# A change to a kernel

A Trainium2 kernel in Tile. Each change is traced through the code before it is run; then its result is given, and at the end why.

## The inputs

From the reference program:

~~~python
D_MODEL = 1024
BATCH = 1
SEQ = 1024
DEPTH = 1
D_MIX = D_MODEL
D_ATTN = D_MIX // 2
D_POOL = D_MIX - D_ATTN
HEAD_DIM = 64
N_Q_HEADS = D_ATTN // HEAD_DIM
N_KV_HEADS = 2
Q_PER_KV = N_Q_HEADS // N_KV_HEADS
D_KV = N_KV_HEADS * HEAD_DIM
WINDOW = 128
BLOCK = 128
N_BUCKETS = 32
MAX_DISTANCE = 128
POOL_WINDOWS = (2, 4, 8, 16)
N_POOL_GROUPS = len(POOL_WINDOWS)
POOL_GROUP = D_POOL // N_POOL_GROUPS
D_IN = 2 * D_ATTN + 2 * D_KV + 2 * D_POOL
EPS = 1e-6
NEG = -1e30
CHUNK = 64
N_PREV_CHUNKS = 8
BAND_CHUNKS = N_PREV_CHUNKS + 1
N_HEADS = 16
D_ATTN_2 = N_HEADS * HEAD_DIM
D_CONV = D_MODEL
CONV_WIDTH = 3
MAX_REL = 256
D_FF = 4 * D_MODEL
N_BRANCHES = 2
NEG_INF = -1e30
_drawn_inputs = setup_inputs
def setup_inputs(seed=0):
    out = dict(first_inputs(seed))
    for name, value in second_inputs(seed + 1).items():
        if name != "x":
            out[name + "_2"] = value
    return out
def setup_inputs(seed=0):
    import zlib
    import numpy as np
    out = dict(_drawn_inputs(seed))
    spreads = {}
    factors = {'attn_sink': 8.0,
     'q_norm_g_2': 8.0,
     'k_norm_g_2': 8.0,
     'rel_bias_2': 3.345,
     'conv_b_2': 7.381,
     'b_gate_2': 8.0}
    for name, (base, spread) in spreads.items():
        noise = np.random.default_rng([zlib.crc32(name.encode()), seed]).standard_normal(out[name].shape)
        drawn = base * np.exp(spread * noise) if base else spread * noise
        out[name] = __import__('jax').numpy.asarray(drawn.astype(out[name].dtype))
    for name, factor in factors.items():
        out[name] = (out[name] * factor).astype(out[name].dtype)
    return out
~~~

## The kernel

This version passes the check below. Parts that the changes do not touch are left out, as marked.

~~~python
import heapq
import math
from collections import deque
from contextlib import ExitStack
import numpy as np
import concourse.bass as bass
import concourse.tile as tile
from concourse import mybir
from concourse.masks import make_identity
F16 = mybir.dt.float16
F32 = mybir.dt.float32
AF = mybir.ActivationFunctionType
ALU = mybir.AluOpType
AX = mybir.AxisListType
P = 128
S = 1024
D = 1024
# ... lines 18 to 21 left out
SA = 16.0
SW = 256.0
SC = 128.0
IP = 1.0 / (SA * SW)
L1 = 512
L2 = 768
def pieces(n, step=512):
    return [(a, min(a + step, n)) for a in range(0, n, step)]
class Feeder:
    def __init__(self):
        self.q = deque()
        self.pace = 1e9
        self.acc = 0.0
# ... lines 35 to 42 left out
    def spread(self, window):
        self.pace = window / max(1, len(self.q))
    def flush(self):
        while self.q:
            self.q.popleft()()
        self.acc = 0.0
class Later:
    def __init__(self):
        self.q = []
        self.n = 0
        self.now = 0.0
    def after(self, ns, f):
        self.n += 1
        heapq.heappush(self.q, (self.now + ns, self.n, f))
# ... lines 57 to 60 left out
    def flush(self):
        while self.q:
            t, _, f = heapq.heappop(self.q)
            self.now = max(self.now, t)
            f()
def body(ctx, tc, ins, out):
    nc = tc.nc
    uid = [0]
    def nm(s):
        uid[0] += 1
        return f"{s}_{uid[0]}"
    def act(o, i, func=AF.Copy, **kw):
        return nc.scalar.activation(out=o, in_=i, func=func, **kw)
    def stt(o, a, s, b, op0=ALU.mult, op1=ALU.mult):
        return nc.vector.scalar_tensor_tensor(out=o, in0=a, scalar=s, in1=b, op0=op0, op1=op1)
    def vtt(o, a, b, op):
        return nc.vector.tensor_tensor(out=o, in0=a, in1=b, op=op)
    def ptt(o, a, b, op):
        return nc.gpsimd.tensor_tensor(out=o, in0=a, in1=b, op=op)
    def pts(o, a, s1, op0=ALU.mult, s2=None, op1=None):
        kw = dict(scalar2=s2, op1=op1) if op1 is not None else dict(scalar2=None)
        return nc.gpsimd.tensor_scalar(out=o, in0=a, scalar1=s1, op0=op0, **kw)
    ctx.enter_context(tc.manual_schedule())
    def pool(name, bufs=1, space=None, stack=ctx):
        kw = {} if space is None else dict(space=space)
        return stack.enter_context(tc.tile_pool(name=name, bufs=bufs, **kw))
    const = pool("const")
    wpool = pool("wts")
    xnp = pool("xnp")
# ... lines 90 to 92 left out
    def psg():
        return psum.tile([P, 512], F32, tag="g", name=nm("psg"), bufs=4)
    cur = {}
    def phase(stack, name, tw, tb, sw=0, sb=0):
        pl = pool("ps" + name, space=bass.MemoryType.PSUM, stack=stack)
        cur.update(pool=pl, t=(tw, tb), s=(sw, sb))
    def ps(kind):
        w, b = cur[kind]
        return cur["pool"].tile([P, w], F32, tag=kind, name=nm("ps" + kind), bufs=b)
    def pst():
        return ps("t")
    free = deque(range(16))
    owner = {}
    def salloc(shape, dt, name):
        if not free:
            raise RuntimeError(name + str([t.name for _, t in owner.values()]))
        i = free.popleft()
        t = slotp.tile(shape, dt, tag=f"sl{i}", name=nm(name))
        owner[id(t)] = (i, t)
        return t
    def sfree(*ts):
        for t in ts:
            i, _ = owner.pop(id(t))
            free.append(i)
    FA = Feeder()
    FB = Feeder()
    LT = Later()
    def tick(ns):
# ... lines 121 to 158 stand in the diff
        def dma(self):
            if not self.dq:
# ... lines 161 to 207 stand in the diff
        v = wview(w)
        pr = []
        for k in range(ks):
            wh, wl = v[0][:, k, c:c + P], v[1][:, k, c:c + P]
            pr += [(wh, a.rhs(0, k, half)), (wh, a.rhs(1, k, half)), (wl, a.rhs(0, k, half))]
        o = psg()
        gemm(o, pr)
        return o
    def tm(o, w, a, i, c=0, n=256, wn=256):
        v = wview(w, wn)
        pr = []
        for k in range(8):
# ... lines 220 to 231 stand in the diff
        wo_tiles[u] = salloc([P, 2, 2048], F16, "wo")
        return wo_tiles[u]
    unit_c(W1, 512)
    unit_c(W1, 768)
    unit_c(W1, 0)
    unit_c(W1, 1024)
    unit_c(W1, 256)
    unit_c(W1, 1280)
    unit_c(W1, 1536)
    unit_c(W1, 1792)
    unit_c(W1, 2048)
    for r in range(2):
        for c in range(2):
            unit_r(ins["w_out"][0], r * 512, c * 512, wo_dst)
# ... lines 246 to 268 stand in the diff
    make_identity(nc, ident)
    mhalf = const.tile([P, 8], F32, name="mhalf")
    nc.gpsimd.memset(mhalf, -0.5)
    def rstd_of(ssum, scale, name, mul=None):
        n = ssum.shape[-1]
        v = stats.tile([P, n], F32, tag=f"rs{n}", name=nm(name), bufs=4)
        pts(v, ssum, scale, ALU.mult, EPS, ALU.add)
        ptt(v, v, mhalf[:, 0:n], ALU.pow)
        if mul is not None:
            pts(v, v, mul)
        return v
    stats = pool("stats")
    small = {}
    def colload(name, src, n):
        t = const.tile([P, n], F32, name=name)
        nc.scalar.dma_start(out=t, in_=src)
        small[name] = t
        return t
    def norm_tile(sc, xt, g, dst, i, pre=None):
        junk = sc.tile([P, D], F32, tag="junk", name=nm("junk"), bufs=1)
        ss = stats.tile([P, 1], F32, tag="ss1", name=nm("ss"), bufs=4)
        act(junk, xt, AF.Square, accum_out=ss)
        r = rstd_of(ss, 1.0 / D, "rn")
        xn = xnp.tile([P, D], F32, tag="xn", name=nm("xn"), bufs=2)
        stt(xn, xt, r, g)
        def fin():
            t = pst()
# ... lines 296 to 303 stand in the diff
        nc.scalar.dma_start(out=t, in_=src.partition_broadcast(P))
        return t
    h = Act("h")
    with ExitStack() as st0:
        s0 = pool("s0", stack=st0)
        phase(st0, "0", 1024, 2)
        xts = []
        def xload(i):
            t = s0.tile([P, D], F32, tag="x", name=nm("x"), bufs=3)
            nc.sync.dma_start(out=t, in_=ins["x"][0, i * P:(i + 1) * P, :])
            return t
        xts = [xload(0)]
        gpre = bcast(s0, "gpre", ins["pre_norm_g"][0])
        ws.dma()
        ws.dma()
        xts.append(xload(1))
        xts.append(xload(2))
        negsink = const.tile([P, 8], F32, name="negsink")
# ... lines 322 to 328 stand in the diff
        pwst = s0.tile([P, 4, P], F32, name="pwst")
        nc.sync.dma_start(out=pwst, in_=ins["pool_w"][0].rearrange("g c d -> c g d"))
        oneh = s0.tile([32, L1], F32, name="oneh")
        nc.sync.dma_start(out=oneh, in_=ins["c_onehot"])
        rb1 = s0.tile([32, 8], F32, name="rb1")
        nc.sync.dma_start(out=rb1, in_=ins["rel_bias"])
        msk = s0.tile([8, L1], F32, name="msk")
        nc.sync.dma_start(out=msk, in_=ins["c_mask"].partition_broadcast(8))
        v2 = s0.tile([16, L2], F32, name="v2")
        nc.sync.dma_start(out=v2, in_=ins["c_rb2"])
        d1 = dram.tile([8, L1], F32, name="d1")
        d2 = dram.tile([16, L2], F32, name="d2")
        sk1 = dram.tile([8, P, L1 + 1], F32, name="sk1")
        sk2 = dram.tile([16, P, L2 + 1], F32, name="sk2")
        kk = salloc([P, 2, 2, S], F16, "kk")
        vv = salloc([P, 2, NT, P], F16, "vv")
        wkv = None
        fin = None
        vbank = []
        def v_tile(i):
            if i % 4 == 0:
                vbank.append(psg())
            o = vbank[-1]
            tm(o[:, (i % 4) * P:(i % 4 + 1) * P], wkv, h, i, c=128, n=128)
            if i % 4 == 3:
                b = i // 4
                split(vv[:, 0, b * 4:b * 4 + 4, :], vv[:, 1, b * 4:b * 4 + 4, :],
                      o.rearrange("p (i n) -> p i n", i=4), SA * IP)
        for i in range(NT + 2):
            nf = None
            if i < NT:
                nf = norm_tile(s0, xts[i], gpre, h, i)
                if i + 3 < NT:
                    xts.append(xload(i + 3))
            if fin is not None:
                fin()
            fin = nf
# ... lines 366 to 369 left out
            if i == 3:
# ... lines 371 to 376 left out
                v1 = s0.tile([8, L1], F32, name="v1")
# ... lines 378 to 384 left out
        pw = xnp.tile([P, 2, 4, P], F16, tag="xn", name="pw", bufs=2)
        split(pw[:, 0], pw[:, 1], pwst, SW)
        sk2_todo = deque(range(16))
        def sk2_step():
            if sk2_todo:
                hh = sk2_todo.popleft()
                nc.sync.dma_start(out=sk2[hh, :, 0:L2], in_=d2[hh].partition_broadcast(P))
    def toep(t, sk, hh, L, n):
        row = sk[hh].rearrange("a b -> (a b)")
        src = row[0:P * L].rearrange("(a b) -> a b", b=L)[:, 127:127 + n]
        nc.sync.dma_start(out=t, in_=src)
    x1d = dram.tile([S, D], F32, name="x1d")
    class Attn:
        def __init__(self, pools, blk):
            self.sc = pools
            self.blk = blk
            self.nk = 384 if blk == 1 else 640
            self.base = 1 if blk == 1 else 4
            self.ns = 4 if blk == 1 else 6
            self.last = None
            self.pend = deque()
            self.pv = deque()
            self.T = {}
            self.PT = {}
            self.todo = set()
            self.mask = {}
            self.bank = None
# ... lines 412 to 415 left out
            t = self.sc.tile([P, n], F32, tag="T", name=nm("T"), bufs=4)
# ... lines 417 to 439 left out
        def slot(self, it):
            self.norm_prev()
            if it is not None:
                hh, i, q, k, kl, rows = it["h"], it["i"], it["q"], it["k"], it["kl"], it["rows"]
# ... lines 444 to 447 left out
                c0 = (lo - (i - self.base)) * P
# ... lines 449 to 459 left out
            if it is not None:
                pt = self.sc.tile([P, 1 + self.nk], F32, tag="P", name=nm("P"), bufs=4)
                it["P"] = pt
                st = stats.tile([P, 2], F32, tag="st", name=nm("st"), bufs=6)
# ... lines 464 to 470 left out
                nc.vector.tensor_tensor_reduce(out=z, in0=pss[:, 0:n], in1=self.T[hh][:, c0:c0 + n],
                                               scale=-1.0 / SC, scalar=init, op0=ALU.add, op1=ALU.min,
# ... lines 473 to 486 left out
                nc.tensor.transpose(t[:, a * P:(a + 1) * P], it["P"][:, 1 + a * P:1 + (a + 1) * P], ident)
# ... lines 488 to 519 left out
        def flush(self):
            while self.last is not None or self.pend or self.pv:
                self.slot(None)
    with ExitStack() as st1:
        s1 = pool("s1", stack=st1)
        phase(st1, "1", 512, 2, 512, 2)
        mix = Act("mix")
        at = Attn(s1, 1)
# ... lines 528 to 532 left out
        for half in range(2):
# ... lines 534 to 541 left out
        def silu_unit(dst):
            w = ws.get()
            plan()
            for f in range(2):
                for half in range(2):
                    o = fm(w, f * P, h, half)
                    th = s1.tile([P, 512], F32, tag="th", name=nm("th"), bufs=1)
# ... lines 549 to 579 left out
        def push_attn(a, items):
            def step(it):
                def f():
                    if it["i"] == 1:
                        nh = it["h"] + 2
                        if nh < (8 if a.blk == 1 else 16):
                            a.load_T(nh)
                    a.slot(it)
                return f
# ... lines 589 to 607 left out
        def pool_group(u, gi, y):
            wdw = 2 << gi
            left, right = wdw // 2, wdw - 1 - wdw // 2
            steps = []
            lo, hi = 8, 8 + S
            src = u
            for lev in range(gi + 1):
                nxt = s1.tile([P, S + 16], F32, tag=f"pl{lev % 2}", name=nm("pl"), bufs=1)
# ... lines 616 to 621 left out
                src = nxt
            m = s1.tile([P, S + 16], F32, tag=f"pl{(gi + 1) % 2}", name=nm("plm"), bufs=1)
            def fin():
                ptt(src[:, 8:8 + left], src[:, 8:8 + left], edge[:, gi, 0:left], ALU.mult)
                if right:
                    ptt(src[:, 8 + S - right:8 + S], src[:, 8 + S - right:8 + S], edge[:, gi, 8:8 + right], ALU.mult)
                stt(m[:, 8:8 + S], src[:, 8:8 + S], 1.0 / wdw, u[:, 8:8 + S], ALU.mult, ALU.subtract)
            steps.append(fin)
            steps.append(lambda: split(y[:, 0, :], y[:, 1, :], m[:, 8:8 + S], SA))
            for j, f in enumerate(steps):
                LT.after(400 + 1300 * j, f)
        def pool_out(gi, y, sg):
            for half in range(2):
                o = psg()
                c = slice(half * 512, half * 512 + 512)
                gemm(o, [(pw[:, 0, gi, :], y[:, 0, c]), (pw[:, 0, gi, :], y[:, 1, c]), (pw[:, 1, gi, :], y[:, 0, c])])
                m = s1.tile([P, 512], F32, tag="m", name=nm("m"), bufs=1)
                stt(m, o, psc[:, gi:gi + 1], sg[:, c])
                act(mix.rhs(0, 4 + gi, half), m)
                vtt(mix.rhs(1, 4 + gi, half), m, mix.rhs(0, 4 + gi, half), ALU.subtract)
        ups = s1.tile([P, S + 16], F32, name="ups")
        nc.gpsimd.memset(ups[:, 0:8], 0.0)
        nc.gpsimd.memset(ups[:, 8 + S:16 + S], 0.0)
        ys = []
        sgps = []
        for pr in range(2):
            w = ws.get()
            plan()
            y = salloc([P, 2, 2, S], F16, f"y{pr}")
            ys.append(y)
            for f in range(2):
                gi = pr * 2 + f
                for half in range(2):
                    o = fm(w, f * P, h, half)
                    act(ups[:, 8 + half * 512:8 + half * 512 + 512], o, scale=IP)
                pool_group(ups, gi, y[:, f])
                for _ in range(4):
                    sk2_step()
        for pr in range(2):
            sgp = salloc([P, 2, S], F32, f"sgp{pr}")
            sgps.append(sgp)
            w = ws.get()
            if pr == 0:
                plan()
# ... lines 666 to 672 stand in the diff
                    th = s1.tile([P, 512], F32, tag="th", name=nm("th"), bufs=1)
                    act(th, o, AF.Tanh, scale=0.5 * IP)
                    stt(sgp[:, f, half * 512:half * 512 + 512], th, 1.0, o, ALU.add, ALU.mult)
                LT.after(2000, lambda gi=pr * 2 + f, y=ys[pr][:, f], sg=sgp[:, f, :]: pool_out(gi, y, sg))
        FB.flush()
        LT.flush()
        sfree(*ys, *sgps)
        h.free()
    h2 = Act("h2")
    with ExitStack() as st2:
        s2 = pool("s2", stack=st2)
        phase(st2, "2", 1024, 2)
        gpost = bcast(s2, "gpost", ins["post_norm_g"][0])
        pts(gpost, gpost, IP)
        gn1 = bcast(s2, "gn1", ins["norm1_g_2"])
        wo = [ws.get() for _ in range(4)]
        wov = [wview(t, 512) for t in wo]
        for i in range(NT):
            xt = s2.tile([P, D], F32, tag="xr", name=nm("xr"), bufs=2)
            nc.scalar.dma_start(out=xt, in_=ins["x"][0, i * P:(i + 1) * P, :])
            os = []
            sp = stats.tile([P, 2], F32, tag="sp", name=nm("sp"), bufs=2)
            x1 = s2.tile([P, D], F32, tag="x1", name=nm("x1"), bufs=2)
            for nh in range(2):
                pr = []
                for k in range(8):
                    v = wov[(k // 4) * 2 + nh]
                    wh, wl = v[0][:, k % 4, :], v[1][:, k % 4, :]
                    pr += [(mix.lhs(0, k, i), wh), (mix.lhs(0, k, i), wl), (mix.lhs(1, k, i), wh)]
                o = psg()
                gemm(o, pr)
                os.append(o)
                j = s2.tile([P, D], F32, tag="junk", name=nm("junk"), bufs=1)
                act(j[:, 0:512], o, AF.Square, accum_out=sp[:, nh:nh + 1])
            ss = stats.tile([P, 1], F32, tag="ssp", name=nm("ssp"), bufs=2)
            ptt(ss, sp[:, 0:1], sp[:, 1:2], ALU.add)
            r = rstd_of(ss, IP * IP / D, "rp")
# ... lines 710 to 718 left out
    yat = Act("yat")
    with ExitStack() as st3:
        s3 = pool("s3", stack=st3)
        phase(st3, "3", 1024, 1, 1024, 1)
        at = Attn(s3, 2)
# ... lines 724 to 726 left out
        def qk_unit(isq, dst, kl):
            w = ws.get()
            plan()
            for tp in range(4):
# ... lines 731 to 739 left out
                def scale(o=o, r=r, qn=qn):
# ... lines 741 to 743 left out
                def fin(tp=tp, qn=qn):
                    t_ = psg()
                    for t in range(2):
                        for p_ in range(2):
                            nc.tensor.transpose(t_[:, p_ * 256 + t * P:p_ * 256 + t * P + P],
                                                qn[:, t * 256 + p_ * P:t * 256 + p_ * P + P], ident)
                    tv = t_.rearrange("p (a n) -> p a n", a=2)
                    dv = dst.rearrange("p (a z) n -> p a z n", z=2)
                    c = slice(tp * 256, tp * 256 + 256)
                    g = gq if isq else gk
                    hs = [slice(0, 64), slice(64, 128)]
                    for z in range(2):
                        act(dv[hs[z], :, z, c], tv[hs[z]], scale=g[hs[z], :])
                    for z in range(2):
                        lo = dv[hs[1 - z], :, z, c] if isq else kl[hs[z], :, c]
                        stt(lo, tv[hs[z]], g[hs[z], :], dv[hs[z], :, z, c], ALU.mult, ALU.subtract)
                    if not isq:
                        for z in range(2):
                            nc.vector.tensor_copy(dv[hs[1 - z], :, z, c], dv[hs[z], :, z, c])
                LT.after(6200, fin)
        def v_unit(dst):
            w = ws.get()
            plan()
            for tp in range(4):
                o = psg()
                for t in range(2):
                    tm(o[:, t * 256:t * 256 + 256], w, h2, tp * 2 + t)
                ov = o.rearrange("p (t n) -> p t n", t=2)
                split(dst[:, 0, 2 * tp:2 * tp + 2, :], dst[:, 1, 2 * tp:2 * tp + 2, :], ov, SA * IP)
        def attn2_items(g, q, k, kl, v):
            items = []
            for pr in range(2):
                ha = g * 4 + pr * 2
                def evict(o, j, kt=g * 2 + pr):
                    split(yat.quarter(0, kt, j), yat.quarter(1, kt, j), o, SA / 256.0)
                for i in range(NT):
                    for z in range(2):
                        items.append(dict(h=ha + z, i=i, q=q[:, 2 * pr + z, :], k=k[:, 2 * pr + z, :], kl=kl[:, pr, :],
                                          rows=slice(z * 64, z * 64 + 64), b=z, pair=(ha, ha + 1),
# ... lines 783 to 785 left out
        bufs = None
        for g in range(4):
            q = salloc([P, 4, S], F16, "q")
            k = salloc([P, 4, S], F16, "k")
            kl = kls[:, g % 2]
            v = salloc([P, 2, NT, 256], F16, "v")
            qk_unit(True, q, None)
            qk_unit(False, k, kl)
            if g == 0:
                at.load_T(0)
                at.load_T(1)
            v_unit(v)
            LT.flush()
            FA.flush()
            if bufs is not None:
                sfree(*bufs)
            bufs = (q, k, v)
            push_attn(at, attn2_items(g, q, k, kl, v))
            if g == 3:
# ... lines 805 to 878 stand in the diff
        s6 = pool("s6", stack=st6)
        phase(ctx, "6", 1024, 2)
        gn2 = bcast(s6, "gn2", ins["norm2_g_2"])
        def out_unit(w, q, tp):
            o = psg()
            for t in range(2):
                tm(o[:, t * 256:t * 256 + 256], w, mrg, tp * 2 + t)
            c = slice(q * 256, q * 256 + 256)
            stt(x2[tp][:, :, c], o.rearrange("p (t n) -> p t n", t=2), IP, x2[tp][:, :, c], ALU.mult, ALU.add)
        for q in range(2):
            w = ws.get()
            plan()
            for tp in range(4):
                out_unit(w, q, tp)
        w, w_ = ws.get(), ws.get()
        for tp in range(4):
            out_unit(w, 2, tp)
            if tp == 3:
                plan()
            out_unit(w_, 3, tp)
            for t in range(2):
                LT.after(4000 + 1500 * t, norm_tile(s6, x2[tp][:, t, :], gn2, h3, tp * 2 + t))
        mrg.free()
    with ExitStack() as st7:
        s7 = pool("s7", stack=st7)
# ... lines 904 to 924 stand in the diff
                plan()
                v = wview(w, 512)
                c = slice(nh * 512, nh * 512 + 512)
                for i in range(NT):
                    o = psg()
                    pr = []
                    ii = slice(i * P, i * P + P)
                    for k in range(4):
                        pr += [(u.t[0][:, k, ii], v[0][:, k, :]), (u.t[0][:, k, ii], v[1][:, k, :]),
                               (u.t[1][:, k, ii], v[0][:, k, :])]
                    gemm(o, pr)
                    xs = x2[i // 2][:, i % 2, c]
                    stt(xs, o, 1.0 / (4.0 * SW), xs, ALU.mult, ALU.add)
                    if last:
# ... lines 939 to 950 stand in the diff
    m = np.arange(L1) - 255
    n = np.abs(m)
    nf = np.maximum(n, 1).astype(np.float32)
    large = 8 + (np.log(nf / np.float32(8)) / np.float32(math.log(16.0)) * np.float32(8)).astype(np.int32)
    large = np.minimum(large, 15)
    b = np.where(m > 0, 16, 0) + np.where(n < 8, n, large)
    oneh = (np.arange(32)[:, None] == b[None, :]).astype(np.float32)
    mask = np.where(n <= 128, 0.0, NEG).astype(np.float32)
    edge = np.ones((4, 16), np.float32)
    for gi, w in enumerate((2, 4, 8, 16)):
        left, right = w // 2, w - 1 - w // 2
        for t in range(left):
            edge[gi, t] = np.float32(w) / np.float32(t + right + 1)
        for e in range(right):
            t = S - right + e
            edge[gi, 8 + e] = np.float32(w) / np.float32(S - t + left)
    return oneh, mask, edge.reshape(-1)
_INS = ["x", "pre_norm_g", "w_in", "rel_bias", "attn_sink", "pool_w", "pool_scale", "w_out", "post_norm_g",
        "norm1_g_2", "w_in_2", "q_norm_g_2", "k_norm_g_2", "rel_bias_2", "conv_w_2", "conv_b_2", "w_attn_proj_2",
        "w_conv_proj_2", "w_gate_2", "b_gate_2", "w_out_2", "norm2_g_2", "w_up_2", "w_down_2"]
def arrays_of(inputs):
# ... lines 972 to 976 left out
    col = lambda n: a[f"in_{n}"].reshape(-1, P).T
# ... lines 978 to 981 left out
def build(nc, arrays):
    ins = {}
    for k, v in arrays.items():
        ins[k[3:]] = nc.dram_tensor(k, v.shape, mybir.dt.from_np(v.dtype), kind="ExternalInput").ap()
    out = nc.dram_tensor("out", (1, S, D), F32, kind="ExternalOutput").ap()
    with tile.TileContext(nc) as tc:
        with ExitStack() as ctx:
# ... lines 989 to 997 left out
~~~

## The check

Each version is built for the chip and then run in the instruction-level simulator with its race detector on. The run must end, and the outputs must be finite and agree with the reference within bounds. A version can fail by a data race, a semaphore race, a deadlock, NaN or inf, wrong values, a read of memory that it has not written, or a refusal by the build. The simulator fills memory that was never written with NaN and refuses most reads of bytes that still belong to an earlier tile. Tile gives a tile its slot at its first write; tiles of one tag take their slots in the order in which the code first writes them, while other ready work may be reordered; a deadlock over slots is found when the kernel is built.

## Change 1, to the kernel above

~~~diff
--- before.py
+++ after.py
@@ -121,38 +121,92 @@
         LT.tick(ns)
         FA.tick(ns)
         FB.tick(ns)
-    def gemm(o, prods):
+    def gemm(o, prods, start=True, stop=True):
         n = o.shape[-1]
         last = len(prods) - 1
         for j, (l, r) in enumerate(prods):
-            nc.tensor.matmul(o, l, r, start=(j == 0), stop=(j == last))
+            nc.tensor.matmul(o, l, r, start=(start and j == 0), stop=(stop and j == last))
             tick(n * 0.4225)
     def split(hi, lo, src, scale=1.0):
         act(hi, src, scale=scale)
         stt(lo, src, scale, hi, ALU.mult, ALU.subtract)
     class Act:
         def __init__(self, name):
-            self.t = [[salloc([P, 8, 512], F16, f"{name}{h}{f}") for f in range(2)] for h in range(2)]
+            self.t = [[salloc([P, 2, 4, 512], F16, f"{name}{k}{f}") for f in range(2)] for k in range(2)]
         def rhs(self, hl, k, half):
-            return self.t[hl][half][:, k, :]
+            return self.t[k // 4][half][:, hl, k % 4, :]
         def lhs(self, hl, k, i):
-            return self.t[hl][i // 4][:, k, (i % 4) * P:(i % 4 + 1) * P]
+            return self.t[k // 4][i // 4][:, hl, k % 4, (i % 4) * P:(i % 4 + 1) * P]
         def quarter(self, hl, k, j):
-            return self.t[hl][j // 2][:, k, (j % 2) * 256:(j % 2) * 256 + 256]
-        def tok(self, hl, i):
-            return self.t[hl][i // 4][:, :, (i % 4) * P:(i % 4 + 1) * P]
+            return self.t[k // 4][j // 2][:, hl, k % 4, (j % 2) * 256:(j % 2) * 256 + 256]
+        def tok(self, hl, i, kh):
+            return self.t[kh][i // 4][:, hl, :, (i % 4) * P:(i % 4 + 1) * P]
         def free(self):
-            sfree(*[x for r in self.t for x in r])
+            sfree(*[x for r in self.t for x in r if id(x) in owner])
+    class ActP:
+        def __init__(self, name):
+            self.name = name
+            self.t = {}
+        def at(self, k):
+            if k // 2 not in self.t:
+                self.t[k // 2] = salloc([P, 2, 2, S], F16, self.name)
+            return self.t[k // 2]
+        def rhs(self, hl, k, half):
+            return self.at(k)[:, k % 2, hl, half * 512:half * 512 + 512]
+        def lhs(self, hl, k, i):
+            return self.at(k)[:, k % 2, hl, i * P:(i + 1) * P]
+        def free(self):
+            sfree(*self.t.values())
+    def t_steps(h):
+        T = [salloc([P, 2, 4, 512], F16, f"T{j}") for j in range(4)]
+        B = {(k, f): h.t[k][f] for k in range(2) for f in range(2)}
+        def tmp(tag, dt=F32):
+            return spool.tile([P, 512], dt, tag=tag, name=nm(tag), bufs=1)
+        def one(c):
+            g = lambda k, f, hl: B[(k, f)][:, hl, c, :]
+            st = {}
+            def s1():
+                t1 = st["t1"] = tmp("u2")
+                e = tmp("e", F16)
+                vtt(t1, g(0, 1, 0), g(0, 0, 0), ALU.subtract)
+                vtt(e, g(0, 1, 1), g(0, 0, 1), ALU.subtract)
+                vtt(t1, t1, e, ALU.add)
+                split(T[0][:, 0, c, :], T[0][:, 1, c, :], t1)
+            def s2():
+                t2 = st["t2"] = tmp("u3")
+                vtt(t2, g(1, 1, 0), st["t1"], ALU.subtract)
+                vtt(t2, t2, g(1, 1, 1), ALU.add)
+                split(T[1][:, 0, c, :], T[1][:, 1, c, :], t2)
+            def s3():
+                t3 = tmp("c22")
+                e = tmp("e", F16)
+                vtt(t3, g(1, 1, 0), g(0, 1, 0), ALU.subtract)
+                vtt(e, g(1, 1, 1), g(0, 1, 1), ALU.subtract)
+                vtt(t3, t3, e, ALU.add)
+                split(T[2][:, 0, c, :], T[2][:, 1, c, :], t3)
+            def s4():
+                t4 = tmp("p1")
+                vtt(t4, st["t2"], g(1, 0, 0), ALU.subtract)
+                vtt(t4, t4, g(1, 0, 1), ALU.subtract)
+                split(T[3][:, 0, c, :], T[3][:, 1, c, :], t4)
+            return [s1, s2, s3, s4]
+        steps = [f for c in range(4) for f in one(c)]
+        ops = dict(B11=B[(0, 0)], B21=B[(1, 0)], B22=B[(1, 1)], T1=T[0], T2=T[1], T3=T[2], T4=T[3], T=T)
+        return ops, steps
     class Stream:
         def __init__(self):
             self.units = []
-            self.staged = deque()
+            self.staged = {}
             self.dq = deque()
+            self.steps = deque()
+            self.gen = 0
             self.ready = {}
             self.nxt = 0
-        def add(self, halves, dst=None):
+            self.extra = None
+            self.cnt = 0
+        def add(self, halves, dst=None, blocks=None):
             u = len(self.units)
-            self.units.append((halves, dst))
+            self.units.append((halves, dst, blocks))
             for h in range(2):
                 self.dq.append((u, h))
             return u
@@ -161,47 +215,100 @@
                 return
             u, h = self.dq.popleft()
             src, shape, _ = self.units[u][0][h]
-            st = wpool.tile([P, 1024], F32, tag="stage", name=nm("stg"), bufs=2)
+            self.cnt += 1
+            if self.extra is not None and self.cnt % 3 == 0:
+                st = self.extra.tile([P, 1024], F32, tag="stagex", name=nm("stg"), bufs=1)
+            else:
+                st = wpool.tile([P, 1024], F32, tag="stage", name=nm("stg"), bufs=2)
             v = st.rearrange("p (a b) -> p a b", a=shape[0])
             nc.sync.dma_start(out=v, in_=src)
-            self.staged.append((u, h, v))
-        def piece(self):
-            if not self.staged:
-                return
-            u, h, v = self.staged.popleft()
-            halves, dst = self.units[u]
-            if h == 0:
-                w = dst(u) if dst is not None else wpool.tile([P, 2, 2048], F16, tag="w", name=nm("w"), bufs=2)
-                self.ready[u] = w
-            w = self.ready[u]
-            view = halves[h][2]
-            split(view(w, 0), view(w, 1), v, SW)
-            self.dma()
+            self.staged[(u, h)] = v
+        def steps_of(self, u):
+            halves, dst, blocks = self.units[u]
+            if blocks is None:
+                def half(h):
+                    def f():
+                        if h == 0:
+                            self.ready[u] = dst(u) if dst is not None else wpool.tile(
+                                [P, 2, 2048], F16, tag="w", name=nm("w"), bufs=2)
+                        w, v, view = self.ready[u], self.staged.pop((u, h)), halves[h][2]
+                        split(view(w, 0), view(w, 1), v, SW)
+                        self.dma()
+                    return f
+                return [half(0), half(1)]
+            st = {}
+            def s0():
+                wa = wpool.tile([P, 2, 2048], F16, tag="w", name=nm("w"), bufs=2)
+                wb = self.extra.tile([P, 2, 1536], F16, tag="w3", name=nm("w3"), bufs=2)
+                va = wa.rearrange("p z (b k c) -> p z b k c", b=4, k=4)
+                vb = wb.rearrange("p z (b k c) -> p z b k c", b=3, k=4)
+                st["w"] = self.ready[u] = dict(A11=va[:, :, 0], A12=va[:, :, 1], A22=va[:, :, 2], S1=va[:, :, 3],
+                                               S2=vb[:, :, 0], S3=vb[:, :, 1], S4=vb[:, :, 2])
+                A = st["A"] = blocks(self.staged.pop((u, 0)), self.staged.pop((u, 1)))
+                for j in range(1, 5):
+                    st[f"S{j}"] = self.extra.tile([P, 4, P], F32, tag=f"S{j}", name=nm(f"S{j}"), bufs=1)
+                ptt(st["S1"], A["A21"], A["A22"], ALU.add)
+                ptt(st["S3"], A["A11"], A["A21"], ALU.subtract)
+                ptt(st["S2"], st["S1"], A["A11"], ALU.subtract)
+                ptt(st["S4"], A["A12"], st["S2"], ALU.subtract)
+                sp(A["A11"], "A11")
+            def sp(src, b):
+                split(st["w"][b][:, 0], st["w"][b][:, 1], src, SW)
+            def s1():
+                sp(st["A"]["A12"], "A12")
+                sp(st["A"]["A22"], "A22")
+                self.dma()
+                self.dma()
+            def s2():
+                sp(st["S1"], "S1")
+                sp(st["S3"], "S3")
+            def s3():
+                sp(st["S2"], "S2")
+                sp(st["S4"], "S4")
+            return [s0, s1, s2, s3]
+        def fill(self):
+            if not self.steps and self.gen < len(self.units):
+                u = self.gen
+                self.gen += 1
+                self.steps.extend((u, f) for f in self.steps_of(u))
+        def step(self):
+            self.fill()
+            if self.steps:
+                self.steps.popleft()[1]()
+        def pending(self, n):
+            c = len(self.steps)
+            for u in range(self.gen, min(self.gen + n, len(self.units))):
+                c += 2 if self.units[u][2] is None else 4
+            return c
         def get(self):
             FB.flush()
             u = self.nxt
             self.nxt += 1
-            while u not in self.ready or any(x[0] == u for x in self.staged):
-                self.piece()
+            while self.gen <= u or any(x == u for x, _ in self.steps):
+                self.step()
             return self.ready.pop(u)
     ws = Stream()
-    def unit_c(w, c0, dst=None):
+    def unit_c(w, c0, dst=None, seven=False):
         def half(h):
             src = w[h * 512:(h + 1) * 512, c0:c0 + 256].rearrange("(k p) c -> p k c", p=P)
             return src, (4, 256), lambda t, hl: t[:, hl, h * 1024:(h + 1) * 1024].rearrange("p (k c) -> p k c", k=4)
-        return ws.add([half(0), half(1)], dst)
+        def blocks(v0, v1):
+            return dict(A11=v0[:, :, 0:P], A21=v0[:, :, P:2 * P], A12=v1[:, :, 0:P], A22=v1[:, :, P:2 * P])
+        return ws.add([half(0), half(1)], dst, blocks if seven else None)
     def unit_r(w, r0, c0, dst=None):
         def half(h):
             a = r0 + h * 256
             src = w[a:a + 256, c0:c0 + 512].rearrange("(k p) c -> p k c", p=P)
             return src, (2, 512), lambda t, hl: t[:, hl, h * 1024:(h + 1) * 1024].rearrange("p (k c) -> p k c", k=2)
         return ws.add([half(0), half(1)], dst)
-    def unit_x(w, ca, cb):
+    def unit_x(w, ca, cb, seven=False):
         def half(h):
             c0 = (ca, cb)[h]
             src = w[:, c0:c0 + 128].rearrange("(k p) c -> p k c", p=P)
             return src, (8, 128), lambda t, hl: t[:, hl, :].rearrange("p (k c) -> p k c", k=8)[:, :, h * 128:(h + 1) * 128]
-        return ws.add([half(0), half(1)])
+        def blocks(v0, v1):
+            return dict(A11=v0[:, 0:4], A12=v0[:, 4:8], A21=v1[:, 0:4], A22=v1[:, 4:8])
+        return ws.add([half(0), half(1)], None, blocks if seven else None)
     def wview(w, n=256):
         return [w[:, hl, :].rearrange("p (k c) -> p k c", c=n) for hl in range(2)]
     def fm(w, c, a, half, ks=8):
@@ -220,12 +327,42 @@
             wh, wl = v[0][:, k, c:c + n], v[1][:, k, c:c + n]
             pr += [(a.lhs(0, k, i), wh), (a.lhs(0, k, i), wl), (a.lhs(1, k, i), wh)]
         gemm(o, pr)
+    def seven(w, H, cb):
+        def prods(a, b):
+            r = []
+            for k in range(4):
+                wh, wl = w[a][:, 0, k, :], w[a][:, 1, k, :]
+                hh, hl = H[b][:, 0, k, :], H[b][:, 1, k, :]
+                r += [(wh, hh), (wh, hl), (wl, hh)]
+            return r
+        def tmp(tag):
+            return spool.tile([P, 512], F32, tag=tag, name=nm(tag), bufs=1)
+        def mul(x, y):
+            o = psg()
+            gemm(o, prods(x, y))
+            return o
+        def add(o, x, y, op=ALU.add):
+            vtt(o, x, y, op)
+            return o
+        m1 = mul("A11", "B11")
+        p1 = tmp("p1")
+        act(p1, m1)
+        m6 = mul("S2", "T2")
+        u2 = add(tmp("u2"), m6, p1)
+        cb(0, 0, add(p1, mul("A12", "B21"), p1))
+        m7 = mul("S3", "T3")
+        u3 = add(tmp("u3"), m7, u2)
+        m5 = mul("S1", "T1")
+        cb(1, 1, add(tmp("c22"), m5, u3))
+        u4 = add(u2, m5, u2)
+        cb(1, 0, add(u3, u3, mul("A22", "T4"), ALU.subtract))
+        cb(0, 1, add(u4, mul("S4", "B22"), u4))
     UNIT = 2 * 2 * 24 * 216.0
-    def plan(n=2):
-        for _ in range(n):
-            FB.q.append(ws.piece)
+    def plan(n=1):
+        for _ in range(ws.pending(n)):
+            FB.q.append(ws.step)
         FB.acc = 0.0
-        FB.pace = UNIT * 0.9 / len(FB.q)
+        FB.pace = UNIT * 0.85 / max(1, len(FB.q))
     W1, W2 = ins["w_in"][0], ins["w_in_2"]
     wo_tiles = {}
     def wo_dst(u):
@@ -246,23 +383,28 @@
     for g in range(4):
         for b in range(3):
             unit_c(W2, b * 1024 + g * 256)
+    def conv_units(f, seven):
+        unit_x(W2, 4096 + f * P, 5120 + f * P, seven)
+        unit_x(W2, 4096 + (f + 1) * P, 5120 + (f + 1) * P, seven)
+        unit_c(W2, 3072 + f * P, None, seven)
+    conv_units(0, False)
     for f in range(0, 8, 2):
-        unit_x(W2, 4096 + f * P, 5120 + f * P)
-        unit_x(W2, 4096 + (f + 1) * P, 5120 + (f + 1) * P)
-        unit_c(W2, 3072 + f * P)
+        unit_c(ins["w_attn_proj_2"], f * P)
     for f in range(0, 8, 2):
-        unit_c(ins["w_gate_2"], f * P)
-        unit_c(ins["w_attn_proj_2"], f * P)
-        unit_c(ins["w_gate_2"], 1024 + f * P)
+        unit_c(ins["w_gate_2"], f * P, None, True)
+    for f in range(2, 8, 2):
+        conv_units(f, True)
+    for f in range(0, 8, 2):
+        unit_c(ins["w_gate_2"], 1024 + f * P, None, True)
         unit_c(ins["w_conv_proj_2"], f * P)
     for f in range(4):
         unit_c(ins["w_out_2"], f * 256)
-    unit_c(ins["w_up_2"], 0)
-    unit_c(ins["w_up_2"], 256)
+    for b in range(2):
+        unit_c(ins["w_up_2"], b * 256)
     for c in range(8):
         if c < 7:
-            unit_c(ins["w_up_2"], (c + 1) * 512)
-            unit_c(ins["w_up_2"], (c + 1) * 512 + 256)
+            for b in range(2):
+                unit_c(ins["w_up_2"], (c + 1) * 512 + b * 256, None, True)
         unit_r(ins["w_down_2"], c * 512, 0)
         unit_r(ins["w_down_2"], c * 512, 512)
     ident = const.tile([P, P], F32, name="ident")
@@ -296,8 +438,8 @@
             for k in range(8):
                 nc.tensor.transpose(t[:, k * P:(k + 1) * P], xn[:, k * P:(k + 1) * P], ident)
             tv = t.rearrange("p (k n) -> p k n", k=8)
-            act(dst.tok(0, i), tv, scale=SA)
-            stt(dst.tok(1, i), tv, SA, dst.tok(0, i), ALU.mult, ALU.subtract)
+            for kh in range(2):
+                split(dst.tok(0, i, kh), dst.tok(1, i, kh), tv[:, kh * 4:kh * 4 + 4, :], SA)
         return fin
     def bcast(sc, name, src):
         t = sc.tile([P, D], F32, name=name)
@@ -322,7 +464,7 @@
         nc.sync.dma_start(out=negsink, in_=ins["attn_sink"][0].partition_broadcast(P))
         cols = const.tile([P, 54], F32, name="cols")
         nc.sync.dma_start(out=cols, in_=ins["c_cols"])
-        psc, gq, gk, bg2, cb = cols[:, 0:4], cols[:, 4:5], cols[:, 5:6], cols[:, 6:22], cols[:, 22:30]
+        psc, gq, gk, bg2, cb_ = cols[:, 0:4], cols[:, 4:5], cols[:, 5:6], cols[:, 6:22], cols[:, 22:30]
         cw = cols[:, 30:54].rearrange("p (j f) -> p j f", j=3)
         edge = const.tile([P, 4, 16], F32, name="edge")
         nc.sync.dma_start(out=edge, in_=ins["c_edge"].rearrange("(g e) -> g e", g=4).partition_broadcast(P))
@@ -666,7 +808,7 @@
             else:
                 FA.flush()
                 sfree(q1, kk, vv, sga1)
-                plan(10)
+                plan(5)
             for f in range(2):
                 for half in range(2):
                     o = fm(w, f * P, h, half)
@@ -805,74 +947,115 @@
                 FA.q.append(at.flush)
             FA.spread((2.85 if g < 3 else 3.3) * UNIT)
         x3.close()
-        with ExitStack() as x4:
-            s4 = pool("s4", stack=x4)
-            ycv = Act("ycv")
-            for f0 in range(0, 8, 2):
-                ts_ = []
-                for f in (f0, f0 + 1):
-                    w = ws.get()
-                    plan()
-                    u = s4.tile([P, S + 2], F32, tag="u", name=nm("u"), bufs=1)
-                    nc.gpsimd.memset(u[:, 0:2], 0.0)
+        ycv = ActP("ycv")
+        def conv_pair(f0, pl, seven_=False):
+            ts_ = []
+            for f in (f0, f0 + 1):
+                w = ws.get()
+                plan()
+                u = pl.tile([P, S + 2], F32, tag="u", name=nm("u"), bufs=1)
+                nc.gpsimd.memset(u[:, 0:2], 0.0)
+                if seven_:
+                    st = {}
+                    def cb(i, j, c):
+                        if (i, j) == (1, 0):
+                            stt(u[:, 2:514], c, IP * IP, st[(0, 0)])
+                        elif (i, j) == (0, 1):
+                            stt(u[:, 514:1026], c, IP * IP, st[(1, 1)])
+                        else:
+                            st[(i, j)] = c
+                    seven(w, H2, cb)
+                else:
                     for half in range(2):
                         o = fm(w, 0, h2, half)
-                        cg = s4.tile([P, 512], F32, tag="cg", name=nm("cg"), bufs=1)
+                        cg = pl.tile([P, 512], F32, tag="cg", name=nm("cg"), bufs=1)
                         act(cg, o, scale=IP)
                         o = fm(w, P, h2, half)
                         stt(u[:, 2 + half * 512:2 + half * 512 + 512], o, IP, cg)
-                    t = xnp.tile([P, S], F32, tag="xn", name=nm("cv"), bufs=2)
-                    nc.vector.tensor_scalar(out=t, in0=u[:, 2:2 + S], scalar1=cw[:, 2, f:f + 1],
-                                            scalar2=cb[:, f:f + 1], op0=ALU.mult, op1=ALU.add)
-                    stt(t, u[:, 1:1 + S], cw[:, 1, f:f + 1], t, ALU.mult, ALU.add)
-                    stt(t, u[:, 0:S], cw[:, 0, f:f + 1], t, ALU.mult, ALU.add)
-                    ts_.append(t)
-                w = ws.get()
-                plan()
+                t = xnp.tile([P, S], F32, tag="xn", name=nm("cv"), bufs=2)
+                nc.vector.tensor_scalar(out=t, in0=u[:, 2:2 + S], scalar1=cw[:, 2, f:f + 1],
+                                        scalar2=cb_[:, f:f + 1], op0=ALU.mult, op1=ALU.add)
+                stt(t, u[:, 1:1 + S], cw[:, 1, f:f + 1], t, ALU.mult, ALU.add)
+                stt(t, u[:, 0:S], cw[:, 0, f:f + 1], t, ALU.mult, ALU.add)
+                ts_.append(t)
+            w = ws.get()
+            plan()
+            def fin(z, half, o):
+                c = slice(half * 512, half * 512 + 512)
+                stt(ts_[z][:, c], o, SA * IP, ts_[z][:, c])
+                act(ycv.rhs(0, f0 + z, half), ts_[z][:, c])
+                vtt(ycv.rhs(1, f0 + z, half), ts_[z][:, c], ycv.rhs(0, f0 + z, half), ALU.subtract)
+            if seven_:
+                seven(w, H2, fin)
+            else:
                 for z in range(2):
                     for half in range(2):
-                        o = fm(w, z * P, h2, half)
-                        c = slice(half * 512, half * 512 + 512)
-                        stt(ts_[z][:, c], o, SA * IP, ts_[z][:, c])
-                        act(ycv.rhs(0, f0 + z, half), ts_[z][:, c])
-                        vtt(ycv.rhs(1, f0 + z, half), ts_[z][:, c], ycv.rhs(0, f0 + z, half), ALU.subtract)
-                if f0 == 2:
-                    FA.flush()
+                        fin(z, half, fm(w, z * P, h2, half))
+        with ExitStack() as x4:
+            conv_pair(0, pool("s4", stack=x4))
+        FA.flush()
         sfree(*bufs)
         sfree(kls)
-    mrg = Act("mrg")
+    spool = pool("seven")
+    ws.extra = spool
+    ws.dma()
     with ExitStack() as st4:
         s5 = pool("s5", stack=st4)
+        H2, steps = t_steps(h2)
+        FA.q.extend(steps)
+        FA.spread(2.6 * UNIT)
+        tA = []
         for f0 in range(0, 8, 2):
-            th = [s5.tile([P, 4, 512], F32, tag=f"th{b}", name=nm("th"), bufs=1) for b in range(2)]
-            for b, src in ((0, yat), (1, ycv)):
-                w = ws.get()
-                plan()
-                for z in range(2):
-                    for half in range(2):
-                        o = fm(w, z * P, h2, half)
-                        act(th[b][:, 2 * z + half, :], o, AF.Tanh, bias=bg2[:, b * 8 + f0 + z:b * 8 + f0 + z + 1], scale=0.5 * IP)
-                if f0 == 6 and b == 1:
-                    h2.free()
-                w = ws.get()
-                plan()
-                for z in range(2):
-                    for half in range(2):
-                        o = fm(w, z * P, src, half)
-                        t = th[b][:, 2 * z + half, :]
-                        stt(t, t, 1.0, o, ALU.add, ALU.mult)
-                        if b == 1:
-                            m = s5.tile([P, 512], F32, tag="mg", name=nm("mg"), bufs=2)
-                            vtt(m, th[0][:, 2 * z + half, :], t, ALU.add)
-                            split(mrg.rhs(0, f0 + z, half), mrg.rhs(1, f0 + z, half), m, 0.5 * SA * IP)
-                if f0 == 6 and b == 0:
-                    yat.free()
-                if f0 == 6 and b == 0:
-                    x2 = []
-                    for j in range(4):
-                        t = salloc([P, 2, D], F32, "x2")
-                        nc.scalar.dma_start(out=t, in_=x1d[j * 256:(j + 1) * 256, :].rearrange("(t p) n -> p t n", p=P))
-                        x2.append(t)
+            w = ws.get()
+            plan()
+            if f0 == 6:
+                FA.flush()
+                sfree(h2.t[0][1])
+            ta = salloc([P, 2, S], F32, "tA")
+            tA.append(ta)
+            for z in range(2):
+                for half in range(2):
+                    o = fm(w, z * P, yat, half)
+                    act(ta[:, z, half * 512:half * 512 + 512], o)
+        yat.free()
+        def gate(b, f0, dst):
+            w = ws.get()
+            plan()
+            def cb(i, j, c):
+                bi = b * 8 + f0 + i
+                dst(i, j, lambda th: act(th, c, AF.Tanh, bias=bg2[:, bi:bi + 1], scale=0.5 * IP))
+            seven(w, H2, cb)
+        for f0 in range(0, 8, 2):
+            def dst(i, j, f, ta=tA[f0 // 2]):
+                th = s5.tile([P, 512], F32, tag="th", name=nm("th"), bufs=2)
+                f(th)
+                t = ta[:, i, j * 512:j * 512 + 512]
+                stt(t, th, 1.0, t, ALU.add, ALU.mult)
+            gate(0, f0, dst)
+        for f0 in range(2, 8, 2):
+            conv_pair(f0, s5, True)
+        mrg = ActP("mrg")
+        for f0 in range(0, 8, 2):
+            th = [xnp.tile([P, D], F32, tag="xn", name=nm("th"), bufs=2) for _ in range(2)]
+            gate(1, f0, lambda i, j, f: f(th[i][:, j * 512:j * 512 + 512]))
+            if f0 == 6:
+                sfree(h2.t[0][0], h2.t[1][0], h2.t[1][1], *H2["T"])
+                x2 = []
+                for j in range(4):
+                    t = salloc([P, 2, D], F32, "x2")
+                    nc.scalar.dma_start(out=t, in_=x1d[j * 256:(j + 1) * 256, :].rearrange("(t p) n -> p t n", p=P))
+                    x2.append(t)
+            w = ws.get()
+            plan()
+            for z in range(2):
+                for half in range(2):
+                    o = fm(w, z * P, ycv, half)
+                    c = slice(half * 512, half * 512 + 512)
+                    t = th[z][:, c]
+                    stt(t, t, 1.0, o, ALU.add, ALU.mult)
+                    vtt(t, tA[f0 // 2][:, z, c], t, ALU.add)
+                    split(mrg.rhs(0, f0 + z, half), mrg.rhs(1, f0 + z, half), t, 0.5 * SA * IP)
+            sfree(tA[f0 // 2])
         ycv.free()
     h3 = Act("h3")
     with ExitStack() as st6:
@@ -904,21 +1087,28 @@
         class U:
             def __init__(self):
                 self.t = [salloc([P, 4, S], F16, "u") for _ in range(2)]
-        def up_chunk(u):
+        H3, steps = t_steps(h3)
+        FA.q.extend(steps)
+        FA.spread(1.8 * UNIT)
+        def up_chunk(u, seven_):
             for b in range(2):
                 w = ws.get()
                 plan()
-                for half in range(2):
-                    for z in range(2):
-                        o = fm(w, z * P, h3, half)
-                        r = s7.tile([P, 512], F32, tag="r", name=nm("r"), bufs=2)
-                        act(r, o, AF.Relu, scale=2.0 * IP)
-                        c = slice(half * 512, half * 512 + 512)
-                        uh, ul = u.t[0][:, 2 * b + z, c], u.t[1][:, 2 * b + z, c]
-                        act(uh, r, AF.Square)
-                        rr = s7.tile([P, 512], F32, tag="rr", name=nm("rr"), bufs=2)
-                        vtt(rr, r, r, ALU.mult)
-                        vtt(ul, rr, uh, ALU.subtract)
+                def fin(z, half, o):
+                    r = s7.tile([P, 512], F32, tag="r", name=nm("r"), bufs=2)
+                    act(r, o, AF.Relu, scale=2.0 * IP)
+                    c = slice(half * 512, half * 512 + 512)
+                    uh, ul = u.t[0][:, 2 * b + z, c], u.t[1][:, 2 * b + z, c]
+                    act(uh, r, AF.Square)
+                    rr = s7.tile([P, 512], F32, tag="rr", name=nm("rr"), bufs=2)
+                    vtt(rr, r, r, ALU.mult)
+                    vtt(ul, rr, uh, ALU.subtract)
+                if seven_:
+                    seven(w, H3, fin)
+                else:
+                    for half in range(2):
+                        for z in range(2):
+                            fin(z, half, fm(w, z * P, h3, half))
         def down_chunk(u, last):
             for nh in range(2):
                 w = ws.get()
@@ -939,12 +1129,14 @@
                         nc.sync.dma_start(out=out[i * P:(i + 1) * P, c], in_=xs)
             sfree(*u.t)
         prev = U()
-        up_chunk(prev)
+        up_chunk(prev, False)
+        FA.flush()
+        sfree(h3.t[0][1])
         for c in range(8):
             nxt = None
             if c < 7:
                 nxt = U()
-                up_chunk(nxt)
+                up_chunk(nxt, True)
             down_chunk(prev, c == 7)
             prev = nxt
 def _consts():
~~~

### Trace

1. The hunks in order.
   - `gemm` gains `start`/`stop`, both True by default.
   - `Act` becomes [k half][token half] tiles `[P, 2, 4, 512]` F16. `ActP`, lazy in slots, is new.
   - `t_steps` is new: four slots T, and tags u2, u3, c22, p1 and e in `spool`.
   - `Stream` is rebuilt as steps, with tags stagex, w3 and S1..S4.
   - `unit_c` and `unit_x` gain blocks. `seven` is new. `plan` counts steps.
   - The unit order changes.
   - `norm_tile`'s `fin` writes per k half.
   - `cb` becomes `cb_`, and `plan(10)` becomes `plan(5)`.
   - The conv, gate and projection section is rewritten.
   - In the last phase `t_steps(h3)` goes into `FA`, and seven-product up chunks follow.

2. `Act` layout. `[P, 2, 4, 512]` F16 is 8192 bytes, the same as `[P, 8, 512]`. `rhs(hl, 5, half)` gives `t[1][half][:, hl, 1, :]`. `tok(hl, i, kh)` gives a `[P, 4, 128]` view, matching `tv[:, kh*4:kh*4+4, :]`. Writer and reader agree, so the layout closes.

3. Algebra of `seven`.
   - The code forms S1=A21+A22, S2=S1-A11, S3=A11-A21, S4=A12-S2, T1=B12-B11, T2=B22-T1, T3=B22-B12 and T4=T2-B21.
   - Then C11=M(A11,B11)+M(A12,B21), C22=U3+M5, C21=U3-A22·T4 and C12=U2+M5+S4·B22. That is Winograd's form.
   - For `unit_c`, v0 is k half 0 and columns 0:P are output half 0, so A21 is `v0[:, :, P:2P]`. For `unit_x`, v1 is the second column block, so A21 is `v1[:, 0:4]`. Both agree.
   - In the conv callback, (0,0) and (1,1) are kept in p1 and c22. Neither is rewritten before (1,0) and (0,1) use it.
   - Each vector add has at most one PSUM input, and `ptt` touches SBUF only, as the Trainium skill requires in "PSUM — Partial Sum Buffer". The algebra and operands close.

4. Slot count, 16 slots of 8 KiB.
   - After attention: h2 4, yat 4, ycv 1, T 4, which is 13. tA for f0=0,2,4 makes 16.
   - At f0=6, `FA.flush()` and `sfree(h2.t[0][1])` give 15, and ta gives 16. `yat.free()` leaves 12.
   - Three more ycv slots give 15. The first mrg slot gives 16, and `sfree(tA[0])` gives 15. f0=2 and f0=4 repeat that.
   - At f0=6, freeing 3+4 leaves 8. x2 makes 12, mrg makes 13, and freeing the last tA and ycv gives 8.
   - h3 makes 12, and `mrg.free()` gives 8. T makes 12 and U makes 14. Freeing h3.t[0][1] gives 13, and the next U gives 15.
   - `salloc` never finds `free` empty. B12 is the only B block absent from the seven products, so freeing it early is sound once the T steps are done.

5. Shared tags u2, u3, c22 and p1, all with bufs=1. Could `seven` take u2 while `t1` still awaits its use in `s2`? In st4 the h2 steps run during the yat `fm` loop and `FA.flush()` stands before the first gate. In st7 `FA.flush()` stands after `up_chunk(prev, False)` and before the first `up_chunk(nxt, True)`. No cycle arises there.

6. Weight stream.
   - A seven unit's `s0` pops both staged halves, and `s1` calls `self.dma()` twice. Each plain half calls it once. The extra `ws.dma()` adds a third half in flight.
   - If that third half falls on tag stage, it waits for the oldest half. That half's release needs only it and its partner, both issued earlier.
   - w has two buffers for units u and u+1, and w3 likewise. No cycle is found.

7. Space.
   - `spool` holds 4096 + 2·6144 + 4·2048 + 4·2048 + 1024 = 33792 bytes. s5 holds th 4096 and u 4104.
   - Slots are 131072, wts 8192+16384, and xnp 8192. The sum is 205832 bytes against about 208 KiB, which is 212992.
   - const shows ident 512, mhalf 32, negsink 32, cols 216 and edge 256, and stats tags are small. Padding and lines left out prevent an exact total, but about 7 KiB is left for these.

8. h2 is written in st2 and, for its last token tile, early in st3, and read by the q/k/v units all through st3. The steps come long afterwards, so every byte is written first. This closes.

9. `t_steps(h3)`. Who writes h3, and when?
   - The writer is `fin` of `norm_tile`, queued by `LT.after(4000 + 1500 * t, norm_tile(s6, ..., tp * 2 + t))`.
   - For tp=3 these are token tiles 6 and 7, due 4000 and 5500 ns of tick time after the last `out_unit(w_, 3, tp)`.
   - After that come `mrg.free()`, the opening of st7, `s7 = pool(...)`, class U and `H3, steps = t_steps(h3)`. No `LT.flush()` stands among these lines, and they issue no matmul, so no tick passes.

10. When do the steps run?
   - There are 4·4 = 16. UNIT is 2·2·24·216 = 20736. `FA.spread(1.8 * UNIT)` gives pace = 37324.8/16 = 2332.8 ns.
   - `up_chunk(prev, False)` calls `ws.get()`, which flushes FB only, then `plan()`, then `fm(w, 0, h3, 0)`. Each matmul has n=512 and ticks 216.3 ns, on LT first, then FA, then FB.
   - The bodies of `Feeder.tick` and `Later.tick` are left out. Their fields, `pace`/`acc` and `now`, give the usual reading: FA pops one step per pace, and LT pops what is due.
   - FA reaches 2332.8 at the 11th matmul (2379 ns). LT reaches 4000 only at the 19th (4110 ns) and 5500 at the 26th (5624 ns). An `acc` not at zero would only bring the step earlier.

11. What does the step at matmul 11 read?
   - It is `s1` for c=0: `vtt(t1, g(0, 1, 0), g(0, 0, 0), ALU.subtract)`.
   - `g(0, 1, 0)` is `h3.t[0][1][:, 0, 0, :]`, all 512 columns, which are token tiles 4 to 7.
   - Tiles 4 and 5 are written: after tp=2, the two `out_unit` calls of tp=3 tick 2·48·108.2 = 10383 ns, past 5500.
   - Tiles 6 and 7, columns 256:512, are written only by the two pending `fin` calls. `dst.tok(0, 6, 0)` and `dst.tok(0, 7, 0)` are traced later than this read.

12. Could dependency tracking put the read after those writes? It follows the traced order. The write comes after the read, so it becomes a write-after-read and is held behind the read. The columns therefore hold no data of this tile in any schedule. The slot served other tiles before, so its bytes are an earlier tile's, and the simulator refuses such a read.

13. Why does the ordinary reader escape? `up_chunk(prev, False)` keeps half as the outer loop. Half 0 reads tiles 0 to 3 for 2·24 matmuls (10383 ns), so both `fin` calls have been traced before half 1 reads tiles 6 and 7. The T steps have no such delay: `s1` reads B12 first. `s2` is due at 4666 ns, when tile 7 is still missing, and it reads `g(1, 1, 0)`.

14. Weighing. Algebra, slots, tag reuse and stream order close. The one fault found is the first T step on h3, which reads 256 columns of `h3.t[0][1]` before the deferred transposes write them. It follows from 2333 ns against 4000 and 5500 ns and does not depend on engine timing. The residual doubt is the left-out tick bodies and the space total. The expected failure is a refused read of memory not yet written by its tile, late in the kernel.

Verdict before the run: it reads memory that it has not written, or goes out of bounds (chance of passing: 6 in 100).

### Result

The version read memory that it had not written, or went out of bounds.

~~~text
RuntimeError: Attempt to read data for sbuf tensor h301_2205_14333 (id: 1474) accessed memory that's potentially conflicting with
  - T2_1748_10879 (line 110, 
~~~

## Trying a fix

Steps 9 to 11 found it. The refused tile `h301_2205` is `h3.t[0][1]`, B12 of `t_steps(h3)`; its bytes still belong to `T2_1748`, a slot tile of `t_steps(h2)`. The message is cut after "line 110". The pending `fin` calls must be traced before the first step.

~~~diff
--- before.py
+++ after.py
@@ -1088,4 +1088,5 @@
             def __init__(self):
                 self.t = [salloc([P, 4, S], F16, "u") for _ in range(2)]
+        LT.flush()
         H3, steps = t_steps(h3)
         FA.q.extend(steps)
~~~

`LT.flush()` traces the `fin` calls of token tiles 6 and 7 before any T step enters `FA`, so all 512 columns of `h3.t[0][1]` have writers. The calls use `xnp` tiles and the PSUM pool of phase 6, which is opened on `ctx` and still live. No slot or byte is added. The remaining risk is a later fault that the refused read hid, such as wrong values or a race in the seven-product up chunks; the traced algebra makes that less likely. Chance of passing: 86 in 100.

The patched version passed the check.

The run confirms that the refused read is gone and that no other check objects; the patched version was not run on a chip. The patch cures the fault: both `fin` calls are traced before `FA` holds a step. It gives up spreading their transposes among the matmuls of `up_chunk(prev, False)`. Queuing the T steps through `LT`, due after both writers, would be another place to mend; if any were still in `LT` at the end of `up_chunk(prev, False)`, an `LT.flush()` would then have to stand before `sfree(h3.t[0][1])`, since `FA.flush()` would not trace those steps.

## Why change 1 failed

The deciding rule comes from the code's traced order: dependencies follow that order, so a write traced after a read can only wait for it. The refusal comes from the checker's stated rule on bytes of an earlier tile.

Before the change, `h3` was read only by `fm` in `up_chunk`, whose outer loop over half put 48 matmuls ahead of the first read of token tiles 6 and 7.

By the code, a chip would be harmed too: for c=0, T1 would be formed from stale bytes, and T2 and T4 are built on that result; `s3`, which forms T3, is due at 6998 ns, after both writers.

The trace in hindsight. The trace's verdict was right. Steps 9 to 11 decided it, and they hold on recount: 11th, 19th and 26th matmul, and 10383 ns for both `out_unit` calls of tp=3 and for half 0 of `up_chunk`. Step 12 foresaw the refusal of an earlier tile's bytes. Step 10 rested on left-out bodies of `tick`, with the reading stated; step 7 could not form a full space total. The patched version keeps the slots, tags, stream order and pools, so its pass settles those doubts of steps 4 to 7 for this check.

To carry over. When a change adds paced steps that read a tile whose writers sit in a delayed queue, compare the first step's due time with the last writer's in tick time, and check that every column it reads is written by then.
